# A change to a kernel

A Trainium2 kernel in raw Bass. Each change is traced through the code before it is run; then its result is given, and at the end why.

## The inputs

From the reference program:

~~~python
D_MODEL = 1024
BATCH = 1
SEQ = 256
DEPTH = 4
N_MIXERS = 3
SB_HEADS = 16
SB_HEAD_DIM = D_MODEL // SB_HEADS
SB_BLOCK = 128
SSD_EXPAND = 2
SSD_D_INNER = SSD_EXPAND * D_MODEL
SSD_HEAD_DIM = 64
SSD_HEADS = SSD_D_INNER // SSD_HEAD_DIM
SSD_GROUPS = 8
SSD_HPG = SSD_HEADS // SSD_GROUPS
SSD_STATE = 128
SSD_CONV = 4
SSD_CHUNK = 128
SSD_CONV_DIM = SSD_D_INNER + 2 * SSD_GROUPS * SSD_STATE
SSD_IN_DIM = SSD_D_INNER + SSD_CONV_DIM + SSD_HEADS
SSD_NORM_GROUP = SSD_D_INNER // SSD_GROUPS
SC_WIDTH = 3
D_FF = 2816
RMS_EPS = 1e-6
N_SB_LAYERS = (DEPTH + 2) // 3
N_SSD_LAYERS = (DEPTH + 1) // 3
N_SC_LAYERS = DEPTH // 3
kernel_name = "hybrid_sb_ssd_shortconv_macaron"
_drawn_inputs = setup_inputs
def setup_inputs(seed: int = 0) -> dict:
    key = jax.random.key(seed)
    ks = jax.random.split(key, 24)
    f32 = jnp.float32
    def wn(k, shape, fan_in):
        return jax.random.normal(k, shape, f32) * (fan_in ** -0.5)
    def gain(k, shape):
        return 1.0 + 0.01 * jax.random.normal(k, shape, f32)
    dt0 = jnp.exp(jax.random.uniform(ks[14], (N_SSD_LAYERS, SSD_HEADS), f32)
                  * (np.log(0.1) - np.log(0.001)) + np.log(0.001))
    dt_bias = dt0 + jnp.log(-jnp.expm1(-dt0))
    return {
        "x": jax.random.normal(ks[0], (BATCH, SEQ, D_MODEL), f32),
        "ffn1_norm": gain(ks[1], (DEPTH, D_MODEL)),
        "ffn1_w_gu": wn(ks[2], (DEPTH, D_MODEL, 2 * D_FF), D_MODEL),
        "ffn1_w_down": wn(ks[3], (DEPTH, D_FF, D_MODEL), D_FF),
        "mix_norm": gain(ks[4], (DEPTH, D_MODEL)),
        "ffn2_norm": gain(ks[5], (DEPTH, D_MODEL)),
        "ffn2_w_gu": wn(ks[6], (DEPTH, D_MODEL, 2 * D_FF), D_MODEL),
        "ffn2_w_down": wn(ks[7], (DEPTH, D_FF, D_MODEL), D_FF),
        "sb_w_qkv": wn(ks[8], (N_SB_LAYERS, D_MODEL, 3 * D_MODEL), D_MODEL),
        "sb_w_o": wn(ks[9], (N_SB_LAYERS, D_MODEL, D_MODEL), D_MODEL),
        "ssd_w_in": wn(ks[10], (N_SSD_LAYERS, D_MODEL, SSD_IN_DIM), D_MODEL),
        "ssd_conv_w": wn(ks[11], (N_SSD_LAYERS, SSD_CONV, SSD_CONV_DIM), SSD_CONV),
        "ssd_conv_b": 0.01 * jax.random.normal(ks[12], (N_SSD_LAYERS, SSD_CONV_DIM), f32),
        "ssd_dt_bias": dt_bias,
        "ssd_a_log": jnp.log(jax.random.uniform(ks[15], (N_SSD_LAYERS, SSD_HEADS), f32, 1.0, 16.0)),
        "ssd_d": gain(ks[16], (N_SSD_LAYERS, SSD_HEADS)),
        "ssd_norm": gain(ks[17], (N_SSD_LAYERS, SSD_D_INNER)),
        "ssd_w_out": wn(ks[18], (N_SSD_LAYERS, SSD_D_INNER, D_MODEL), SSD_D_INNER),
        "sc_w_in": wn(ks[19], (N_SC_LAYERS, D_MODEL, 3 * D_MODEL), D_MODEL),
        "sc_conv_w": wn(ks[20], (N_SC_LAYERS, SC_WIDTH, D_MODEL), SC_WIDTH),
        "sc_w_out": wn(ks[21], (N_SC_LAYERS, D_MODEL, D_MODEL), D_MODEL),
        "final_norm": gain(ks[22], (D_MODEL,)),
    }
def setup_inputs(seed=0):
    import zlib
    import numpy as np
    out = dict(_drawn_inputs(seed))
    spreads = {}
    factors = {'ffn1_norm': 5.483,
     'mix_norm': 2.973,
     'ffn2_norm': 7.427,
     'ssd_conv_b': 26.811,
     'ssd_d': 64.0,
     'ssd_norm': 56.256,
     'final_norm': 31.819}
    for name, (base, spread) in spreads.items():
        noise = np.random.default_rng([zlib.crc32(name.encode()), seed]).standard_normal(out[name].shape)
        drawn = base * np.exp(spread * noise) if base else spread * noise
        out[name] = __import__('jax').numpy.asarray(drawn.astype(out[name].dtype))
    for name, factor in factors.items():
        out[name] = (out[name] * factor).astype(out[name].dtype)
    return out
~~~

## The kernel

This version passes the check below. Parts that the changes do not touch are left out, as marked.

~~~python
from contextlib import ExitStack
import concourse.bass as bass
from concourse import mybir
F32 = mybir.dt.float32
F32R = mybir.dt.float32r
ACT = mybir.ActivationFunctionType
ALU = mybir.AluOpType
P = 128
SEQ, D, DFF = 256, 1024, 2816
HALVES = SEQ // P
KD = D // P
NB = D // 512
QUARTERS = NB * HALVES
FFN_W = 256
GROUPS = DFF // FFN_W
# ... lines 16 to 18 left out
SSD_IN, SSD_INNER, SSD_G, SSD_HPG, SSD_P, SSD_N = 6176, 2048, 8, 4, 64, 128
SSD_HEADS = SSD_G * SSD_HPG
# ... lines 21 to 27 left out
PHASES = [("ffn", 0, 0), ("attention", 0, 0), ("ffn", 0, 1),
# ... lines 29 to 32 left out
def at(value, step=None, per_step=0):
    return value if step is None else step * per_step + value
def build_trunk(nc, x, ffn1_norm, ffn1_w_gu, ffn1_w_down, mix_norm, ffn2_norm, ffn2_w_gu,
# ... lines 36 to 38 left out
    base, total = [], 0
    for kind, _, _ in PHASES:
# ... lines 41 to 49 left out
        return before(p, attention=1, ssd=1, conv=1)
    def raw_base(p):
        return before(p, ssd=3 * SSD_G, conv=2 * KD)
    def chan_base(p):
        return before(p, ssd=4 * SSD_G, conv=KD)
    def tap_base(p):
        return before(p, ssd=3 * 4 * SSD_G, conv=SC_W * KD)
    def src_base(p):
        return before(p, ssd=SSD_G, conv=KD)
    def mt_base(p):
        return before(p, attention=4, ssd=SSD_G, conv=KD)
    def mtp_base(p):
        return before(p, attention=4, ssd=SSD_G)
    def ssd_chunk(g, c):
        return (2 * g, 2 * g + 1, SSD_INNER // P + g, SSD_INNER // P + SSD_G + g)[c]
    def out_blocks(kind):
        return {"attention": (12, 2), "ssd": (25, 4), "conv": (16, 2)}[kind]
    def rows(w, r0, nr, c0, nc_):
        return w[r0:r0 + nr * P, c0:c0 + nc_].rearrange("(k p) c -> p k c", p=P)
    def mixer_block(kind, index, i):
        if kind == "attention":
            wqkv, wo = sb_w_qkv[index], sb_w_o[index]
            if i < 4:
                n, kh = divmod(i, 2)
                return [(0, 512, 4, 512, rows(wqkv, 512 * kh, 4, 2 * D + 512 * n, 512))]
            if i < 12:
# ... lines 76 to 82 stand in the diff
            if i == 0:
                return [(0, SSD_HEADS, KD, SSD_HEADS, rows(win, 0, KD, SSD_IN - SSD_HEADS, SSD_HEADS))]
            if i < 9:
                n, kh = divmod(i - 1, 2)
                return [(0, 512, 4, 512, rows(win, 512 * kh, 4, 512 * n, 512))]
            if i < 25:
                g, kh = divmod(i - 9, 2)
                b0 = 2 * SSD_INNER
# ... lines 91 to 104 stand in the diff
        kind, i = PHASES[p][0], n - base[p]
        if kind == "ssd" and i == 0:
            return KD * SSD_HEADS
        return 4 * 3 * P if kind == "conv" and i < 16 else BLOCK
    loaded, so_far = [], [0] * STAGE_SLOTS
    for p, (kind, _, index) in enumerate(PHASES):
        for i in range(BLOCKS[kind]):
            n = base[p] + i
# ... lines 113 to 123 left out
    with ctx:
        ctx.enter_context(nc.allow_non_contiguous_dma(reason="parameter rows"))
        def sb(name, shape, dt=F32):
            return ctx.enter_context(nc.sbuf_tensor(name, shape, dt))
        def sem(name):
            return ctx.enter_context(nc.semaphore(name))
# ... lines 130 to 135 left out
        ht_hi = sb("ht_hi", [P, 2, SEQ], F32R)
        ht_lo = sb("ht_lo", [P, 2, SEQ], F32R)
        mt_hi = sb("mt_hi", [P, 2 * KD, SEQ], F32R)
        mt_lo = sb("mt_lo", [P, 2 * KD, SEQ], F32R)
# ... lines 140 to 185 left out
        xd = area(2 * 256).rearrange("p (h c) -> p h c", h=2)
# ... lines 187 to 190 left out
        y_sb = area(2 * 256).rearrange("p (h c) -> p h c", h=2)
        yg = area(2 * 256).rearrange("p (h c) -> p h c", h=2)
        c_sb = area(2 * SEQ, True).rearrange("p (b t) -> p b t", b=2)
        ch = area(2 * SEQ).rearrange("p (b t) -> p b t", b=2)
        u_sb = area(2 * SEQ).rearrange("p (b t) -> p b t", b=2)
        bu = area(2 * SEQ).rearrange("p (b t) -> p b t", b=2)
# ... lines 197 to 203 left out
        yss = sb("yss", [P, 2])
        yms = sb("yms", [P, 4])
        yrstd = sb("yrstd", [P, 2])
        bank = [ctx.enter_context(nc.psum_tensor(f"bank{i}", [P, 512], F32)) for i in range(8)]
        up = bank[4:6]
        tb = bank[6:8]
        def acc(i):
            return bank[i]
# ... lines 212 to 214 left out
        block_used = sem("block_used")
# ... lines 216 to 224 left out
        acc_ready = sem("acc_ready")
# ... lines 226 to 239 left out
        ht_lo_done = sem("ht_lo_done")
        mt_ps = sem("mt_ps")
        mt_src = sem("mt_src")
        mt_hi_done = sem("mt_hi_done")
        mt_lo_done = sem("mt_lo_done")
        v_ps, v_done = sem("v_ps"), sem("v_done")
        qk_ps, qk_done = sem("qk_ps"), sem("qk_done")
# ... lines 247 to 253 left out
        raw_ps, tap_first, tap_done, chan_done = sem("raw_ps"), sem("tap_first"), sem("tap_done"), sem("chan_done")
        tok_ps, tok_act, tok_dve = sem("tok_ps"), sem("tok_act"), sem("tok_dve")
        xdt_done = sem("xdt_done")
# ... lines 257 to 262 stand in the diff
            if i == 3:
                eng.wait_ge(block_used, base[p + 1])
# ... lines 265 to 272 stand in the diff
            kind, layer, which = PHASES[p]
            first = 4 * KD if kind != "ffn" else gain_of[("ffn", which)]
            return first + KD * layer
# ... lines 276 to 339 left out
        def _(pool):
# ... lines 341 to 360 left out
            pool.affine_select(out=bar[:, :], in_=bar[:, :], compare_op=ALU.is_gt, fill=-1e30,
                               base=0, pattern=[[1, P]], channel_multiplier=-1).then_inc(const_done, 1)
# ... lines 363 to 384 left out
        def _(act):
            def split(n, step=None):
                if n >= total:
                    return
                s, q, c = n % STAGE_SLOTS, n % SPLIT_SLOTS, block_columns(n)
                act.wait_ge(stage_in[s], at(loaded[n], step, 2 * LOOP_BLOCKS // STAGE_SLOTS * 16))
                if n >= SPLIT_SLOTS:
                    act.wait_ge(block_used, at(n - SPLIT_SLOTS + 1, step, LOOP_BLOCKS))
                act.activation(w_hi[q][:, 0:c], stage[s][:, 0:c], ACT.Copy).then_inc(hi_done, 1)
            def entry(p):
                kind = PHASES[p][0] if p < n_phases else None
                def square(i):
# ... lines 397 to 401 left out
                    act.activation(squares[:, i, :], x_res[:, h, 512 * n:512 * (n + 1)], ACT.Square,
                                   accum_out=ss[:, i:i + 1]).then_inc(sq_done, 1)
                def x_hi(i):
                    h, n = i % 2, i // 2
                    act.wait_ge(xg_done, QUARTERS * p + i + 1)
                    act.activation(xt_hi[:, 4 * n:4 * (n + 1), h * P:(h + 1) * P],
                                   xg[:, i, :].rearrange("p (k t) -> p k t", k=4),
                                   ACT.Copy).then_inc(xt_hi_done, 1)
# ... lines 410 to 413 left out
                else:
                    for i in range(QUARTERS):
                        square(i)
                    if kind is not None:
                        for i in range(QUARTERS):
                            x_hi(i)
            def ffn(p):
                f = nth("ffn", p)
# ... lines 422 to 428 stand in the diff
                    for h in range(HALVES):
                        if h == 0:
                            act.wait_ge(half0_done, at(G + 1, step, 2))
                        else:
                            act.wait_ge(block_used, at(blk_b(p, g) + 1, step, LOOP_BLOCKS))
# ... lines 434 to 452 left out
            def attention(p):
# ... lines 454 to 491 left out
                for j in range(4):
                    split(b0 + 8 + 2 * j)
                    for m in range(HEADS_PER_J):
# ... lines 495 to 503 left out
                        act.activation(z_ln[:, h % 2, :], z_exp[:, h % 2, :], ACT.Ln, bias=1.0).then_inc(ln_done, 1)
                        if j >= 1 and m == 0:
# ... lines 506 to 512 stand in the diff
                            qk_copy(j + 1, 2 * m - 3)
# ... lines 514 to 520 stand in the diff
                split(b0 + 2)
                act.add_instruction(mybir.InstLoadActFuncSet(
                    act_func_set_id=LOG_EXP_SET, name=nc.get_next_instruction_name(),
                    engine=mybir.EngineType.Activation))
                def small_vectors():
                    act.wait_ge(cum2_ps, 1)
                    act.activation(acum[:, :], tb[1][:, 0:CH], ACT.Copy).then_inc(dt_act, 1)
# ... lines 528 to 559 left out
                def conv_first(g, c):
# ... lines 561 to 563 left out
                    else:
                        act.wait_ge(block_used, b0 + 11 + 2 * g)
                    if g >= 1:
                        act.wait_ge(chan_done, chan_base(p) + 4 * (g - 1) + c + 1)
                    t = TAPS + (SSD_CONV - 1) * (SSD_CONV_DIM // P) + k
                    act.activation(chan[:, c, :], bank[c][:, 0:SEQ], ACT.Identity,
                                   bias=par[:, CBIAS + k:CBIAS + k + 1], scale=par[:, t:t + 1]).then_inc(tap_first, 1)
# ... lines 571 to 581 stand in the diff
                    act.activation(mt_hi[:, 2 * g:2 * g + 2, :], yg[:, :, :], ACT.Copy).then_inc(mt_hi_done, 1)
                split(b0 + 12)
# ... lines 584 to 608 stand in the diff
                split(b0 + 2)
                for j in range(KD):
                    b = j % 2
                    split(b0 + 3 + 2 * j)
                    act.wait_ge(raw_ps, raw_base(p) + 2 * j + 1)
                    act.activation(c_sb[:, b, :], bank[3 * b][:, 0:SEQ], ACT.Copy).then_inc(chan_done, 1)
                    act.wait_ge(tap_done, tap_base(p) + 3 * j + 1)
                    t = SCTAPS + (SC_W - 1) * KD + j
                    act.activation(u_sb[:, b, :], ch[:, b, :], ACT.Copy, scale=par[:, t:t + 1]).then_inc(tap_first, 1)
                    act.wait_ge(mt_src, src_base(p) + j + 1)
                    act.activation(mt_hi[:, j, :], bu[:, b, :], ACT.Copy).then_inc(mt_hi_done, 1)
                    if j < KD - 1:
# ... lines 621 to 627 left out
            act.activation(par[:, :], tb[0][:, 0:N_NORM + N_TAP + N_REST], ACT.Copy).then_inc(par_sb, 1)
# ... lines 629 to 633 left out
        def _(dve):
            def split(n, step=None):
                if n >= total:
                    return
                s, q, c = n % STAGE_SLOTS, n % SPLIT_SLOTS, block_columns(n)
                dve.wait_ge(hi_done, at(n + 1, step, LOOP_BLOCKS))
                dve.tensor_tensor(w_lo[q][:, 0:c], stage[s][:, 0:c], w_hi[q][:, 0:c].bitcast(F32),
                                  ALU.subtract).then_inc(lo_done, 1)
# ... lines 642 to 650 left out
            def entry(p):
# ... lines 652 to 662 left out
                def lo(i):
# ... lines 664 to 685 left out
                for h in range(HALVES):
# ... lines 687 to 690 left out
                    else:
                        dve.tensor_scalar(xn[:, h, :], x_res[:, h, :], rstd[:, h:h + 1], None,
                                          ALU.mult).then_inc(xn_done, 1)
                if kind is not None:
                    gain(0)
                    gain(1)
                    lo(0)
                    gain(2)
                    lo(1)
                    gain(3)
                    lo(2)
                    lo(3)
            def ffn(p):
                f = nth("ffn", p)
# ... lines 705 to 712 stand in the diff
                        dve.wait_ge(silu_done, at(2 * G + h + 1, step, 4))
                        dve.scalar_tensor_tensor(hid[:, h, :], up[h][:, FFN_W:2 * FFN_W], rstd[:, h:h + 1],
                                                 sg[:, h, :], ALU.mult, ALU.mult).then_inc(gated, 1)
                def group(g, step=None):
                    if g >= 1:
                        split(base[p] + 3 * g + 1, step)
                        hidden_lo(g - 1, step)
                    split(base[p] + 3 * g + 2, step)
# ... lines 721 to 730 left out
            def attention(p):
# ... lines 732 to 742 left out
                def o_lo(j):
                    dve.wait_ge(mt_hi_done, mt_base(p) + j + 1)
                    dve.tensor_tensor(mt_lo[:, 2 * j:2 * j + 2, :], tb[0][:, :].rearrange("p (j t) -> p j t", j=2),
                                      mt_hi[:, 2 * j:2 * j + 2, :].bitcast(F32), ALU.subtract).then_inc(mt_lo_done, 1)
                for j in range(4):
                    split(b0 + 8 + 2 * j)
                    for m in range(HEADS_PER_J):
# ... lines 750 to 756 left out
                        dve.wait_ge(sp_step, HEADS * 2 * a + 2 * h + 1)
                        diag = softplus[:, h % 2, :].rearrange("p (b c) -> p b c", b=3)[:, 0:3:2, :]
                        dve.tensor_tensor(diag, diag, keep[:, :].unsqueeze(1).to_broadcast([P, 2, P]),
# ... lines 760 to 770 stand in the diff
                dve.wait_ge(semaphore, value)
            def ssd(p):
                b0 = base[p]
# ... lines 774 to 777 left out
                dve.wait_ge(block_used, b0 + 1)
                dve.wait_ge(bc_in, 48)
                dve.tensor_tensor(pair(row(0)), pair(tb[0][:, 0:CH]), both(dt_bias_bc[:, :]), ALU.add).then_inc(dt_dve, 1)
# ... lines 781 to 808 left out
                def taps(g, c):
                    k = ssd_chunk(g, c)
                    dve.wait_ge(tap_first, chan_base(p) + 4 * g + c + 1)
                    for i in range(1, SSD_CONV):
                        t = TAPS + (SSD_CONV - 1 - i) * (SSD_CONV_DIM // P) + k
                        dve.scalar_tensor_tensor(chan[:, c, i:SEQ], bank[c][:, 0:SEQ - i], par[:, t:t + 1],
                                                 chan[:, c, i:SEQ], ALU.mult, ALU.add).then_inc(tap_done, 1)
                        dve.wait_ge(tap_done, tap_base(p) + 3 * (4 * g + c) + i)
                def y_gain(g):
                    dve.wait_ge(mt_ps, mtp_base(p) + g + 1)
                    dve.tensor_tensor(yg[:, :, :], tb[0][:, :].rearrange("p (c t) -> p c t", c=2),
                                      by_column(par[:, YNORM + 2 * g:YNORM + 2 * g + 2], SEQ),
                                      ALU.mult).then_inc(mt_src, 1)
                def y_lo(g):
                    dve.wait_ge(mt_hi_done, mt_base(p) + g + 1)
                    dve.tensor_tensor(mt_lo[:, 2 * g:2 * g + 2, :], yg[:, :, :],
                                      mt_hi[:, 2 * g:2 * g + 2, :].bitcast(F32), ALU.subtract).then_inc(mt_lo_done, 1)
                def heads(v):
                    return v.rearrange("p (r d) -> p r d", r=SSD_HPG)
                for c in range(4):
                    taps(0, c)
# ... lines 830 to 837 stand in the diff
                        x_tok = heads(tb[0][:, 256 * h:256 * (h + 1)])
                        col = SSD_HEADS * h + h0
                        last = dve.tensor_tensor(heads(xdt[:, h, :]), x_tok,
                                                 by_column(dts[:, 6, col:col + SSD_HPG], SSD_P), ALU.mult)
# ... lines 842 to 844 left out
                    dve.tensor_tensor(heads(x_end), heads(xdt[:, 0, :]),
                                      by_column(to_end[:, h0:h0 + SSD_HPG], SSD_P), ALU.mult).then_inc(tok_dve, 1)
                    dve.wait_ge(tok_act, g + 1)
                    dve.tensor_tensor(cb[:, :, :], tb[1][:, 0:256].rearrange("p (c l) -> p c l", c=2),
                                      upper[:, :].unsqueeze(1).to_broadcast([P, 2, P]), ALU.mult).then_inc(tok_dve, 1)
# ... lines 850 to 861 stand in the diff
                    dve.tensor_tensor(heads(y_sb[:, 1, :]), heads(up[1][:, 256:512]),
                                      by_column(e_off[:, h0:h0 + SSD_HPG], SSD_P), ALU.mult).then_inc(y_step, 1)
                    chain(y_step, 5 * g + 3, dve.tensor_tensor(xd[:, 1, :], up[0][:, 256:512], xd[:, 1, :], ALU.add))
                    chain(y_step, 5 * g + 4, dve.tensor_tensor(y_sb[:, 1, :], y_sb[:, 1, :], xd[:, 1, :], ALU.add))
                    dve.wait_ge(y_act, 3 * g + 1)
                    dve.tensor_tensor(y_sb[:, :, :], y_sb[:, :, :], z_sb[:, :, 256 * g:256 * (g + 1)],
                                      ALU.mult).then_inc(y_step, 1)
                    if g < SSD_G - 1:
                        taps(g + 1, 3)
                    dve.wait_ge(y_rstd, g + 1)
                    for h in range(HALVES):
                        dve.tensor_scalar(y_sb[:, h, :], y_sb[:, h, :], yrstd[:, h:h + 1], None,
# ... lines 874 to 880 stand in the diff
                split(b0 + 2)
                for j in range(KD):
                    b = j % 2
                    split(b0 + 3 + 2 * j)
                    dve.wait_ge(raw_ps, raw_base(p) + 2 * j + 2)
                    dve.wait_ge(chan_done, chan_base(p) + j + 1)
                    dve.tensor_tensor(ch[:, b, :], bank[3 * b + 1][:, 0:SEQ], c_sb[:, b, :], ALU.mult).then_inc(tap_done, 1)
                    dve.wait_ge(tap_first, chan_base(p) + j + 1)
                    for i in range(1, SC_W):
                        t = SCTAPS + (SC_W - 1 - i) * KD + j
                        dve.scalar_tensor_tensor(u_sb[:, b, i:SEQ], ch[:, b, 0:SEQ - i], par[:, t:t + 1],
                                                 u_sb[:, b, i:SEQ], ALU.mult, ALU.add).then_inc(tap_done, 1)
                        dve.wait_ge(tap_done, tap_base(p) + 3 * j + i + 1)
                    dve.wait_ge(block_used, b0 + 2 * j + 2)
                    dve.tensor_tensor(bu[:, b, :], bank[3 * b + 2][:, 0:SEQ], u_sb[:, b, :], ALU.mult).then_inc(mt_src, 1)
                    dve.wait_ge(mt_hi_done, mt_base(p) + j + 1)
                    dve.tensor_tensor(mt_lo[:, j, :], bu[:, b, :], mt_hi[:, j, :].bitcast(F32),
                                      ALU.subtract).then_inc(mt_lo_done, 1)
                    if j < KD - 1:
                        split(b0 + 4 + 2 * j)
                for i in range(18, 22):
# ... lines 902 to 906 left out
            for p, (kind, _, _) in enumerate(PHASES):
# ... lines 908 to 911 left out
        def _(pe):
            def products(out_, stationary, moving, start, stop):
                pe.matmul(out_, stationary[0], moving[0], start=start, stop=False)
                pe.matmul(out_, stationary[0], moving[1], start=False, stop=False)
                return pe.matmul(out_, stationary[1], moving[0], start=False, stop=stop)
            def block_in(n, step=None):
                pe.wait_ge(lo_done, at(n + 1, step, LOOP_BLOCKS))
            def w_pair(n, c0, cols):
                q = n % SPLIT_SLOTS
                return w_hi[q][:, c0:c0 + cols], w_lo[q][:, c0:c0 + cols]
            def x_pair(k, t0=0, tokens=SEQ):
                return xt_hi[:, k, t0:t0 + tokens], xt_lo[:, k, t0:t0 + tokens]
            def transpose_entry(p, i):
# ... lines 925 to 938 left out
                for k in range(4):
                    mm = pe.transpose(tb[i % 2][:, k * P:(k + 1) * P],
                                      src[:, h, 512 * n + k * P:512 * n + (k + 1) * P], ident[:, :])
                mm.then_inc(xt_ps, 1)
            def entry_early(p, i):
                if p < n_phases and PHASES[p][0] == "ffn" and i >= 2:
                    transpose_entry(p, i - 2)
# ... lines 946 to 949 left out
            def ffn(p):
                f = nth("ffn", p)
                def gate_up(g, kh, step=None):
                    G = GROUPS * f + g
                    n = (blk_a, blk_b)[kh](p, g)
                    block_in(n, step)
                    for h in range(HALVES):
                        if g == 0:
                            pe.wait_ge(xt_lo_done, QUARTERS * p + 2 * kh + h + 1)
                        if kh == 0 and G >= 1:
                            pe.wait_ge(gated, at(2 * (G - 1) + h + 1, step, 4))
                        for k in range(4):
                            mm = products(up[h][:, :], x_pair(4 * kh + k, h * P, P), w_pair(n, 512 * k, 512),
                                          start=kh == 0 and k == 0, stop=kh == 1 and k == 3)
                        if kh == 1 and h == 0:
                            mm.then_inc(half0_done, 1)
                    mm.then_inc(block_used, 1)
                def hidden_t(g, step=None):
                    G = GROUPS * f + g
                    pe.wait_ge(gated, at(2 * G + 2, step, 4))
                    for j in range(2):
                        for h in range(HALVES):
# ... lines 972 to 987 stand in the diff
                        if i == 3:
                            mm.then_inc(block_used, 1)
                        if g == GROUPS - 1:
                            entry_early(p + 1, i)
                def group(g, step=None):
                    gate_up(g, 0, step)
# ... lines 994 to 1000 stand in the diff
                with pe.Fori(0, (LOOP_TO - LOOP_FROM) // 2) as step:
# ... lines 1002 to 1030 stand in the diff
                                  start=kh == 0 and k == 0, stop=kh == 1 and k == 3)
                if signal is not None:
                    mm.then_inc(signal, 1)
            def attention(p):
                a, b0 = nth("attention", p), base[p]
                pe.wait_ge(xt_lo_done, QUARTERS * (p + 1))
                for nb in range(NB):
                    for kh in range(2):
                        n = b0 + 2 * nb + kh
                        block_in(n)
                        for h in range(HALVES):
                            for k in range(4):
                                mm = products(bank[4 + 2 * nb + h][:, :], x_pair(4 * kh + k, h * P, P),
# ... lines 1044 to 1079 left out
                def values(h):
# ... lines 1081 to 1092 left out
                    mm = pe.matmul(o(1), w[:, SEQ:SEQ + P], v(1), start=False, stop=True)
                    if m == HEADS_PER_J - 1:
                        mm.then_inc(o_ps, 1)
                def o_transpose(j):
                    pe.wait_ge(o_done, 4 * a + j + 1)
                    if j >= 1:
                        pe.wait_ge(mt_lo_done, mt_base(p) + j)
                    for c in range(2):
                        for h in range(HALVES):
                            mm = pe.transpose(tb[0][:, c * SEQ + h * P:c * SEQ + (h + 1) * P],
                                              o_sb[:, h, c * P:(c + 1) * P], ident[:, :])
                    mm.then_inc(mt_ps, 1)
                for s in range(8):
                    qk_slice(0, s)
                for j in range(4):
                    for m in range(HEADS_PER_J):
# ... lines 1109 to 1114 stand in the diff
                        if j >= 1 and m == 1:
                            o_transpose(j - 1)
                        if j < 3:
                            qk_slice(j + 1, 2 * m + 1)
                        if h >= 1:
                            values(h - 1)
# ... lines 1121 to 1127 stand in the diff
                block_in(b0)
                for h in range(HALVES):
                    for k in range(KD):
                        mm = products(tb[0][:, SSD_HEADS * h:SSD_HEADS * (h + 1)], x_pair(k, h * P, P),
                                      w_pair(b0, SSD_HEADS * k, SSD_HEADS), start=k == 0, stop=k == KD - 1)
                mm.then_inc(block_used, 1)
                def z_block(nb):
                    for kh in range(2):
                        n = b0 + 1 + 2 * nb + kh
                        block_in(n)
                        for h in range(HALVES):
                            if kh == 0 and nb >= 1:
                                pe.wait_ge(zz_done, 2 * (nb - 1) + h + 1)
                            for k in range(4):
                                mm = products(up[h][:, :], x_pair(4 * kh + k, h * P, P), w_pair(n, 512 * k, 512),
# ... lines 1143 to 1146 left out
                for nb in range(4):
# ... lines 1148 to 1155 left out
                    for s in range(4 * nb, 4 * nb + 4):
# ... lines 1157 to 1161 left out
                        for r in range(SSD_HPG):
                            col = SSD_HEADS * c + SSD_HPG * g + r
                            mm = pe.matmul(tb[s % 2][:, r * P:(r + 1) * P],
                                           dts[:, 0, col:col + 1].to_broadcast([P, P]), upper[:, :],
                                           start=True, stop=True)
                        mm.then_inc(seg_ps, 1)
                def xbc_slice(g, s):
                    kh, c = divmod(s, 4)
                    n = b0 + 9 + 2 * g + kh
                    if c == 0:
                        block_in(n)
                    if kh == 0 and g >= 1:
                        pe.wait_ge(tap_done, tap_base(p) + 3 * (4 * (g - 1) + c + 1))
                    by_channel(n, kh, c, 512, bank[c][:, 0:SEQ],
# ... lines 1176 to 1184 stand in the diff
                            mm = pe.transpose(tb[0][:, 256 * h + P * c:256 * h + P * (c + 1)],
                                              chan[:, c, h * P:(h + 1) * P], ident[:, :])
                    mm.then_inc(tok_ps, 1)
                    for c in range(2):
                        pe.matmul(tb[1][:, c * P:(c + 1) * P], chan[:, 2, c * P:(c + 1) * P],
                                  chan[:, 3, c * P:(c + 1) * P], start=True, stop=True)
                    pe.transpose(tb[1][:, 256:384], chan[:, 2, 0:P], ident[:, :]).then_inc(tok_ps, 1)
                def diagonal(g):
                    pe.wait_ge(tok_act, g + 1)
                    pe.wait_ge(tok_dve, 4 * g + 1)
                    if g >= 1:
                        pe.wait_ge(y_step, 5 * (g - 1) + 3)
# ... lines 1197 to 1204 left out
                                      xdt[:, c, SSD_P * r:SSD_P * (r + 1)], start=True, stop=True)
                def carried(g):
                    pe.wait_ge(hp_done, g + 1)
# ... lines 1208 to 1213 stand in the diff
                                              y_sb[:, h, c * P:(c + 1) * P], ident[:, :])
                    mm.then_inc(mt_ps, 1)
# ... lines 1216 to 1242 stand in the diff
                for j in range(KD):
                    if j >= 2:
                        pe.wait_ge(mt_src, src_base(p) + j - 1)
                    for kh in range(2):
                        n = b0 + 2 * j + kh
                        block_in(n)
                        for c in range(3):
                            by_channel(n, kh, c, 3 * P, bank[3 * (j % 2) + c][:, 0:SEQ],
                                       block_used if c == 2 else (raw_ps if kh == 1 else None))
                out_projection(p)
            pe.wait_ge(const_done, 5)
            pe.wait_ge(par_in, 16 * 7)
            for t, n_rows, c0 in ((0, N_NORM, 0), (1, N_TAP, N_NORM), (2, N_REST, N_NORM + N_TAP)):
                mm = pe.transpose(tb[0][:, c0:c0 + n_rows], par_rows[0:n_rows, t, :], ident[0:n_rows, 0:n_rows])
            mm.then_inc(par_ps, 1)
            pe.wait_ge(par_sb, 1)
            for p, (kind, _, _) in enumerate(PHASES):
                entry_rest(p)
                {"ffn": ffn, "attention": attention, "ssd": ssd, "conv": conv_mixer}[kind](p)
# ... lines 1262 to 1278 left out
~~~

## The check

Each version is built for the chip and then run in the instruction-level simulator with its race detector on. The run must end, and the outputs must be finite and agree with the reference within bounds. A version can fail by a data race, a semaphore race, a deadlock, NaN or inf, wrong values, a read of memory that it has not written, or a refusal by the build. The simulator fills memory that was never written with NaN and refuses most reads of bytes that still belong to an earlier tile. The race detector takes semaphore waits and drains, with what follows from them, as order. Queue order serves between TensorE's matmuls and transposes, except in the row-tile case below; on another engine it does not order a compute instruction's write after an earlier compute instruction's read, whatever the distance. It also counts as data races, when nothing orders them, two engines on one PSUM bank and 32-partition quadrant, reads included; two matmuls from different row tiles of one tiling mode into one bank and quadrant; and two Pool instructions in which different Q7 cores both read or both write the same 16 partitions, the cores being counted from each operand's start partition. A wait on an engine's compute instruction covers its earlier compute instructions. Most reads of SBUF or PSUM bytes last written under another tensor's name are refused, padding included.

## Change 1, to the kernel above

~~~diff
--- before.py
+++ after.py
@@ -76,7 +76,7 @@
                 j, kh = divmod(i - 4, 2)
                 return [(0, 256, 4, 512, rows(wqkv, 512 * kh, 4, 256 * j, 256)),
                         (256, 256, 4, 512, rows(wqkv, 512 * kh, 4, D + 256 * j, 256))]
-            n, kh = divmod(i - 12, 2)
+            kh, n = divmod(i - 12, NB)
             return [(0, 512, 4, 512, rows(wo, 512 * kh, 4, 512 * n, 512))]
         if kind == "ssd":
             win, wout = ssd_w_in[index], ssd_w_out[index]
@@ -91,14 +91,14 @@
                 return [(0, 256, 4, 512, rows(win, 512 * kh, 4, SSD_INNER + 256 * g, 256)),
                         (256, 128, 4, 512, rows(win, 512 * kh, 4, b0 + P * g, P)),
                         (384, 128, 4, 512, rows(win, 512 * kh, 4, b0 + SSD_G * SSD_N + P * g, P))]
-            n, kq = divmod(i - 25, 4)
+            kq, n = divmod(i - 25, NB)
             return [(0, 512, 4, 512, rows(wout, 512 * kq, 4, 512 * n, 512))]
         win, wout = sc_w_in[index], sc_w_out[index]
         if i < 16:
             j, kh = divmod(i, 2)
             return [(P * s, P, 4, 3 * P, rows(win, 512 * kh, 4, D * c + P * j, P))
                     for s, c in enumerate((1, 2, 0))]
-        n, kh = divmod(i - 16, 2)
+        kh, n = divmod(i - 16, NB)
         return [(0, 512, 4, 512, rows(wout, 512 * kh, 4, 512 * n, 512))]
     def block_columns(n):
         p = max(q for q in range(n_phases) if base[q] <= n)
@@ -257,6 +257,10 @@
         wdec_done, hp_ps, hp_done, y_ps = sem("wdec_done"), sem("hp_ps"), sem("hp_done"), sem("y_ps")
         y_step, y_act, y_pool, y_rstd, y_done = sem("y_step"), sem("y_act"), sem("y_pool"), sem("y_rstd"), sem("y_done")
         block = ctx.enter_context(nc.Block())
+        def hidden_pair(g):
+            if g == GROUPS - 1:
+                return mt_hi[:, 0:2, :], mt_lo[:, 0:2, :]
+            return ht_hi[:, :, :], ht_lo[:, :, :]
         gain_of = {("ffn", 0): 0, ("ffn", 1): 2 * 4 * KD}
         def acc_wait(eng, p, i):
             kind = PHASES[p][0]
@@ -265,8 +269,7 @@
             elif kind == "ffn":
                 eng.wait_ge(acc_ready, before(p, ffn=3, attention=2, ssd=2, conv=2) + i + 1)
             elif i == 1:
-                first, nk = out_blocks(kind)
-                eng.wait_ge(block_used, base[p] + first + nk)
+                eng.wait_ge(block_used, base[p + 1] - 1)
             else:
                 eng.wait_ge(acc_ready, before(p, ffn=3, attention=2, ssd=2, conv=2) + i // 2 + 1)
         def gains(p):
@@ -422,7 +425,7 @@
                 def hidden_hi(g, step=None):
                     G = GROUPS * f + g
                     act.wait_ge(ht_ps, at(G + 1, step, 2))
-                    act.activation(ht_hi[:, :, :], tb[0][:, :].rearrange("p (j t) -> p j t", j=2),
+                    act.activation(hidden_pair(g)[0], tb[0][:, :].rearrange("p (j t) -> p j t", j=2),
                                    ACT.Copy).then_inc(ht_hi_done, 1)
                 def silu(g, step=None):
                     G = GROUPS * f + g
@@ -506,7 +509,7 @@
                             o_copy(j - 1)
                         if j >= 1 and m == 1:
                             o_hi(j - 1)
-                        if j < 3 and m == 2:
+                        if m == 2:
                             split(b0 + 9 + 2 * j)
                         if j < 3 and m >= 2:
                             qk_copy(j + 1, 2 * m - 4)
@@ -514,7 +517,7 @@
                 attend(HEADS - 1)
                 o_copy(3)
                 o_hi(3)
-                for i in (15, 16, 17):
+                for i in (16, 17):
                     split(b0 + i)
             def ssd(p):
                 b0 = base[p]
@@ -571,11 +574,18 @@
                 def conv_silu(g, c):
                     act.wait_ge(tap_done, tap_base(p) + 3 * (4 * g + c + 1))
                     act.activation(chan[:, c, :], chan[:, c, :], ACT.Silu).then_inc(chan_done, 1)
+                def y_squares(g):
+                    act.wait_ge(y_step, 5 * (g + 1))
+                    for h in range(HALVES):
+                        act.activation(xd[:, h, :], y_sb[:, h, :], ACT.Square,
+                                       accum_out=yss[:, h:h + 1]).then_inc(y_act, 1)
                 def conv_group(g):
                     for c in range(4):
                         conv_first(g, c)
                         if c >= 1:
                             conv_silu(g, c - 1)
+                        if c == 3 and g >= 1:
+                            y_squares(g - 1)
                     conv_silu(g, 3)
                 def y_hi(g):
                     act.wait_ge(mt_src, src_base(p) + g + 1)
@@ -584,25 +594,22 @@
                 conv_group(0)
                 for g in range(SSD_G):
                     split(b0 + 13 + 2 * g)
-                    if g >= 1:
-                        y_hi(g - 1)
                     act.wait_ge(tok_ps, 2 * g + 2)
                     act.activation(b_tok, tb[1][:, 256:384], ACT.Copy).then_inc(tok_act, 1)
                     z = z_sb[:, :, 256 * g:256 * (g + 1)]
                     if g == 0:
                         act.wait_ge(zz_done, 8)
                     act.activation(z, z, ACT.Silu).then_inc(y_act, 1)
+                    split(b0 + 14 + 2 * g)
                     act.wait_ge(hp_ps, g + 1)
                     act.activation(h_prev, up[1][:, 0:256], ACT.Copy).then_inc(hp_done, 1)
+                    if g >= 1:
+                        y_hi(g - 1)
                     if g < SSD_G - 1:
-                        split(b0 + 14 + 2 * g)
                         conv_group(g + 1)
-                    act.wait_ge(y_step, 5 * (g + 1))
-                    for h in range(HALVES):
-                        act.activation(xd[:, h, :], y_sb[:, h, :], ACT.Square,
-                                       accum_out=yss[:, h:h + 1]).then_inc(y_act, 1)
+                y_squares(SSD_G - 1)
                 y_hi(SSD_G - 1)
-                for i in range(28, 35):
+                for i in range(29, 35):
                     split(b0 + i)
             def conv_mixer(p):
                 b0 = base[p]
@@ -705,8 +712,9 @@
                 def hidden_lo(g, step=None):
                     G = GROUPS * f + g
                     dve.wait_ge(ht_hi_done, at(G + 1, step, 2))
-                    dve.tensor_tensor(ht_lo[:, :, :], tb[0][:, :].rearrange("p (j t) -> p j t", j=2),
-                                      ht_hi[:, :, :].bitcast(F32), ALU.subtract).then_inc(ht_lo_done, 1)
+                    hi, lo = hidden_pair(g)
+                    dve.tensor_tensor(lo, tb[0][:, :].rearrange("p (j t) -> p j t", j=2),
+                                      hi.bitcast(F32), ALU.subtract).then_inc(ht_lo_done, 1)
                 def gate(g, step=None):
                     G = GROUPS * f + g
                     for h in range(HALVES):
@@ -760,11 +768,11 @@
                                           ALU.mult).then_inc(sp_done, 1)
                         if j >= 1 and m == 1:
                             o_lo(j - 1)
-                        if j < 3 and m == 2:
+                        if m == 2:
                             split(b0 + 9 + 2 * j)
                 weigh(HEADS - 1)
                 o_lo(3)
-                for i in (15, 16, 17):
+                for i in (16, 17):
                     split(b0 + i)
             def chain(semaphore, value, instruction):
                 instruction.then_inc(semaphore, 1)
@@ -830,8 +838,6 @@
                 for g in range(SSD_G):
                     split(b0 + 12) if g == 0 else None
                     split(b0 + 13 + 2 * g)
-                    if g >= 1:
-                        y_gain(g - 1)
                     h0 = SSD_HPG * g
                     dve.wait_ge(tok_ps, 2 * g + 1)
                     for h in range(HALVES):
@@ -850,12 +856,16 @@
                     for h in range(HALVES):
                         dve.tensor_tensor(heads(xd[:, h, :]), heads(tb[0][:, 256 * h:256 * (h + 1)]),
                                           by_column(d_bc[:, h0:h0 + SSD_HPG], SSD_P), ALU.mult).then_inc(tok_dve, 1)
+                    split(b0 + 14 + 2 * g)
+                    if g >= 1:
+                        y_gain(g - 1)
+                    if g < SSD_G - 1:
+                        taps(g + 1, 0)
                     if g >= 1:
                         y_lo(g - 1)
                     if g < SSD_G - 1:
-                        split(b0 + 14 + 2 * g)
-                        for c in range(3):
-                            taps(g + 1, c)
+                        taps(g + 1, 1)
+                        taps(g + 1, 2)
                     dve.wait_ge(y_ps, g + 1)
                     dve.wait_ge(tok_dve, 4 * (g + 1))
                     dve.tensor_tensor(y_sb[:, 0, :], up[0][:, 0:256], xd[:, 0, :], ALU.add).then_inc(y_step, 1)
@@ -874,7 +884,7 @@
                                           ALU.mult).then_inc(y_done, 1)
                 y_gain(SSD_G - 1)
                 y_lo(SSD_G - 1)
-                for i in range(28, 35):
+                for i in range(29, 35):
                     split(b0 + i)
             def conv_mixer(p):
                 b0 = base[p]
@@ -972,16 +982,18 @@
                             mm = pe.transpose(tb[0][:, j * SEQ + h * P:j * SEQ + (h + 1) * P],
                                               hid[:, h, j * P:(j + 1) * P], ident[:, :])
                     mm.then_inc(ht_ps, 1)
-                def down(g, step=None):
+                def down(g, step=None, quarters=range(QUARTERS)):
                     G = GROUPS * f + g
                     n = blk_d(p, g)
-                    block_in(n, step)
-                    pe.wait_ge(ht_lo_done, at(G + 1, step, 2))
-                    for i in range(QUARTERS):
+                    if quarters[0] == 0:
+                        block_in(n, step)
+                        pe.wait_ge(ht_lo_done, at(G + 1, step, 2))
+                    hi, lo = hidden_pair(g)
+                    for i in quarters:
                         h, nb = i % 2, i // 2
                         for j in range(2):
                             t = (slice(None), j, slice(h * P, (h + 1) * P))
-                            mm = products(acc(i)[:, :], (ht_hi[t], ht_lo[t]), w_pair(n, D * j + 512 * nb, 512),
+                            mm = products(acc(i)[:, :], (hi[t], lo[t]), w_pair(n, D * j + 512 * nb, 512),
                                           start=g == 0 and j == 0, stop=g == GROUPS - 1 and j == 1)
                         if g == GROUPS - 1 and i < 3:
                             mm.then_inc(acc_ready, 1)
@@ -994,7 +1006,11 @@
                     if g >= 1:
                         hidden_t(g - 1, step)
                     gate_up(g, 1, step)
-                    if g >= 1:
+                    if g == GROUPS - 1:
+                        down(g - 1, step, range(2))
+                        hidden_t(g)
+                        down(g - 1, step, range(2, QUARTERS))
+                    elif g >= 1:
                         down(g - 1, step)
                 for g in range(LOOP_FROM):
                     group(g)
@@ -1002,29 +1018,29 @@
                     for g in (LOOP_FROM, LOOP_FROM + 1):
                         group(g, step)
                 group(GROUPS - 1)
-                hidden_t(GROUPS - 1)
                 down(GROUPS - 1)
-            def out_projection(p):
+            def out_part(p, kq, nb, h):
                 kind = PHASES[p][0]
                 first, nk = out_blocks(kind)
-                count = {"attention": 4, "ssd": SSD_G, "conv": KD}[kind]
-                pe.wait_ge(mt_lo_done, mt_base(p) + count)
-                for nb in range(NB):
-                    for kq in range(nk):
-                        n = base[p] + first + nk * nb + kq
-                        block_in(n)
+                n, i = base[p] + first + NB * kq + nb, 2 * nb + h
+                if h == 0:
+                    block_in(n)
+                    pe.wait_ge(mt_lo_done, mt_base(p) + (4 if kind == "conv" else 2) * (kq + 1))
+                for k in range(4):
+                    t = (slice(None), 4 * kq + k, slice(h * P, (h + 1) * P))
+                    mm = products(acc(i)[:, :], (mt_hi[t], mt_lo[t]), w_pair(n, 512 * k, 512),
+                                  start=kq == 0 and k == 0, stop=kq == nk - 1 and k == 3)
+                if h == 1:
+                    mm.then_inc(block_used, 1)
+                elif kq == nk - 1:
+                    mm.then_inc(acc_ready, 1)
+                if kq == nk - 1:
+                    entry_early(p + 1, i)
+            def out_projection(p, from_kq=0):
+                for kq in range(from_kq, out_blocks(PHASES[p][0])[1]):
+                    for nb in range(NB):
                         for h in range(HALVES):
-                            i = 2 * nb + h
-                            for k in range(4):
-                                t = (slice(None), 4 * kq + k, slice(h * P, (h + 1) * P))
-                                mm = products(acc(i)[:, :], (mt_hi[t], mt_lo[t]), w_pair(n, 512 * k, 512),
-                                              start=kq == 0 and k == 0, stop=kq == nk - 1 and k == 3)
-                            if h == 1:
-                                mm.then_inc(block_used, 1)
-                            elif kq == nk - 1:
-                                mm.then_inc(acc_ready, 1)
-                            if kq == nk - 1:
-                                entry_early(p + 1, i)
+                            out_part(p, kq, nb, h)
             def by_channel(n, kh, c, width, out_, signal):
                 for k in range(4):
                     mm = products(out_, w_pair(n, width * k + P * c, P), x_pair(4 * kh + k),
@@ -1109,6 +1125,10 @@
                         h = HEADS_PER_J * j + m
                         if j < 3:
                             qk_slice(j + 1, 2 * m)
+                        else:
+                            if m == 0:
+                                pe.wait_ge(qk_done, 4 * (4 * a + 4))
+                            out_part(p, 0, m // 2, m % 2)
                         scores(h)
                         if h >= 1:
                             cumulate(h - 1)
@@ -1121,7 +1141,7 @@
                 cumulate(HEADS - 1)
                 values(HEADS - 1)
                 o_transpose(3)
-                out_projection(p)
+                out_projection(p, 1)
             def ssd(p):
                 b0 = base[p]
                 pe.wait_ge(xt_lo_done, QUARTERS * (p + 1))
@@ -1176,9 +1196,9 @@
                                block_used if c == 3 else (raw_ps if kh == 1 else None))
                 def to_tokens(g):
                     pe.wait_ge(chan_done, chan_base(p) + 4 * (g + 1))
-                    if g >= 1:
-                        pe.wait_ge(mt_src, src_base(p) + g)
-                    else:
+                    if g >= 2:
+                        pe.wait_ge(mt_src, src_base(p) + g - 1)
+                    elif g == 0:
                         pe.wait_ge(seg_done, SSD_HPG * 2 * SSD_G)
                     for h in range(HALVES):
                         for c in range(2):
@@ -1208,6 +1228,7 @@
                     pe.matmul(up[1][:, 256:512], chan[:, 3, P:SEQ], h_prev, start=True, stop=True).then_inc(y_ps, 1)
                 def y_transpose(g):
                     pe.wait_ge(y_done, 2 * (g + 1))
+                    pe.wait_ge(tok_dve, 4 * min(g + 2, SSD_G))
                     for c in range(2):
                         for h in range(HALVES):
                             mm = pe.transpose(tb[0][:, c * SEQ + h * P:c * SEQ + (h + 1) * P],
@@ -1216,27 +1237,25 @@
                 for s in range(8):
                     xbc_slice(0, s)
                 for g in range(SSD_G):
-                    nxt = g + 1 < SSD_G
-                    for s in range(2):
-                        if nxt:
-                            xbc_slice(g + 1, s)
+                    def stream(slices):
+                        for s in slices:
+                            if g + 1 < SSD_G:
+                                xbc_slice(g + 1, s)
+                            elif s % 2 == 0:
+                                i = s // 2
+                                pe.wait_ge(tap_done, tap_base(p) + 3 * (4 * g + i + 1))
+                                out_part(p, 0, i // 2, i % 2)
+                    stream((0, 1, 2))
+                    to_tokens(g)
+                    stream((3, 4))
                     if g >= 1:
                         y_transpose(g - 1)
-                    if nxt:
-                        xbc_slice(g + 1, 2)
-                    to_tokens(g)
-                    for s in (3, 4):
-                        if nxt:
-                            xbc_slice(g + 1, s)
                     diagonal(g)
-                    for s in (5, 6):
-                        if nxt:
-                            xbc_slice(g + 1, s)
+                    stream((5, 6))
                     carried(g)
-                    if nxt:
-                        xbc_slice(g + 1, 7)
+                    stream((7,))
                 y_transpose(SSD_G - 1)
-                out_projection(p)
+                out_projection(p, 1)
             def conv_mixer(p):
                 b0 = base[p]
                 pe.wait_ge(xt_lo_done, QUARTERS * (p + 1))
~~~

### Trace

1. The hunks in order.
 - `mixer_block`: output weights become kq-major, `divmod(i - first, NB)`, for attention (first 12), ssd (25) and conv (16).
 - `hidden_pair(g)`: group 10 uses `mt_hi/mt_lo[:, 0:2, :]` in place of `ht_*`.
 - `acc_wait`, i == 1: waits for `block_used` at `base[p + 1] - 1`.
 - ACT and DVE ffn: `hidden_hi` and `hidden_lo` go through `hidden_pair`.
 - ACT and DVE attention: `split(b0 + 15)` moves into j = 3, m = 2; the tail is 16, 17.
 - ACT ssd: `y_squares` moves into `conv_group`, `y_hi` moves after `h_prev`, and `split(b0 + 14 + 2g)` moves earlier.
 - DVE ssd: `y_gain` moves after the `xd` products, and `y_lo` sits between taps 0 and 1.
 - PE ffn: `down(9)` is split around `hidden_t(10)`.
 - PE: `out_part` and `out_projection(p, from_kq)` go kq-major, waiting `mt_lo_done` per kq, into banks 0–3.
 - PE attention: four `out_part` calls at j = 3 behind `qk_done`.
 - PE ssd: `to_tokens` now precedes `y_transpose(g - 1)`, `tb[0]` gets new waits, and four `out_part` calls run in g = 7.

2. Weight order. Attention i = 12..15 gives (kq, n) = (0,0), (0,1), (1,0), (1,1). `out_part` takes `n = base + first + NB * kq + nb`, which is the same order. ssd 25..32 and conv 16..19 agree too. The final block for nb = 0 is `base[p+1] - 2`, so `block_used >= base[p+1] - 1` covers acc(1). `acc_ready` still rises twice, at h = 0 of the last kq. These close.

3. FFN group 10. `down(9, range(2))` waits for `ht_lo_done` of group 9, so both readers of `tb[0]` have finished before `hidden_t(10)` overwrites it. `hidden_hi(10)` writes `mt_hi[:, 0:2]`, while the rest of `down(9)` reads `ht_*`; the buffers differ. Older `mt_*` readers are PE matmuls queued before the transpose that raises `ht_ps`, and the wait on it covers them. `hidden_lo(10)` inherits this through `ht_hi_done`. `quarters[0]` is 2 in the second call, whose waits were already met, and i == 3 raises `block_used` once. A later mixer writes `mt_hi` only after a later PE signal. The buffers are F32R like `ht_*`, with the same shape. This closes.

4. Attention, j = 3. m = 0 runs `out_part(p, 0, 0, 0)`: `qk_done >= 16(a + 1)` covers the copies out of banks 0–3, and `mt_lo_done >= mt_base + 2` comes from `o_lo(1)`, executed at j = 2. Columns 0..3 are exactly j = 0, 1. Block b0+12 was split at j = 2's start and b0+13 at j = 2, m = 2. `SPLIT_SLOTS` is not printed; 3 is the value that fits the printed phase handovers. With 3, `split(b0 + 15)` needs b0+12 used, which m = 1 provides. The banks of `scores` and `cumulate` are left out, but `qk_slice` already occupied banks 0–3 beside them. No fault appears.

5. SSD, `tb[0]`. The order is now `to_tokens(g)`, then `y_transpose(g-1)`. Can tokens overwrite data still being read? For g >= 2, `mt_src >= src_base + g - 1` means `y_gain(g-2)` has read the earlier transposes. For g = 1 there is no such wait, but `chan_done` for group 1 follows `taps(1, 3)`, queued on DVE after the `xd` reads of g = 0. `y_transpose(g-1)` waits `tok_dve >= 4(g+1)`; the printed increments are x_end, cb and two xd, which make 4 per g. `y_transpose(7)` waits `y_done` 16, later than `y_gain(6)` on DVE. Ordered.

6. SSD, cycles. In iteration g, ACT does b_tok, z, split(14+2g), `h_prev`, `y_hi(g-1)`, `conv_group(g+1)`. split(14+2g) needs block b0+11+2g, used by slice 3, which PE runs before `y_transpose` and `diagonal`. DVE finishes `xd` before waiting for `mt_ps`, so `y_transpose(g-1)` gets its `tok_dve`. `y_gain(g-1)` then frees `y_hi`, which frees `conv_first(g+1, 0)` and `taps(g+1, 0)`. `y_squares(g)` waits `y_step` 5(g+1), issued on DVE before `taps(g+1, 3)`; DVE's wait on `y_rstd` comes after those taps. `y_act` still runs z, square, square. No cycle. `xd` and `yss` stay ordered through `y_step` and `y_rstd`.

7. SSD, g = 7. `out_part` for i = 0..3 waits `tap_done` of `taps(7, i)`, so DVE has left bank i, and ACT has too, because `taps` follows `tap_first`. Blocks 25 and 26 were split in iteration 6. split(28) needs block 25, used at s = 2. kq = 3 waits `mt_lo_done` 8. Closes.

8. Conv receives no explicit guard for its banks. `by_channel` writes `bank[3 * (j % 2) + c]`: j = 6 uses banks 0, 1, 2 and j = 7 uses banks 3, 4, 5. `out_part` then writes banks 0..3. The old `out_projection` first waited for `mt_lo_done >= mt_base + 8`, after all reads of j = 6 and 7. The new kq = 0 waits only for `(4 if kind == "conv" else 2) * (kq + 1)` = 4, meaning j = 0..3. Does something else hold PE?

9. Banks 0–2: `block_in(b0 + 16)` needs `lo_done >= b0 + 17`. DVE issues `split(b0 + 16)` at the end of j = 6 (`split(b0 + 4 + 2 * j)`), after that trip's reads of banks 1 and 2. DVE had also waited for `chan_done` of j = 6, which covers ACT's read of bank 0. So acc(0), acc(1) and acc(2) are protected.

10. Bank 3: the j = 7 reader is ACT, `act.activation(c_sb[:, b, :], bank[3 * b][:, 0:SEQ], ...)` with b = 1, after `raw_ps >= raw_base + 15`. PE reaches acc(3) in `out_part(p, 0, 1, 1)`; h = 1 has no wait. The preceding h = 0 call has `block_in(b0 + 17)`, satisfied by DVE's `split(b0 + 3 + 2 * j)` at the start of j = 7. That needs only ACT's `split(b0 + 17)`, which ACT issues before its bank 3 copy. The final in-loop `mt_src` wait on PE (j = 7) is `src_base + 6`, which is j = 5. `mt_lo_done` 4 is earlier still. Thus no chain runs from ACT's bank 3 copy to PE's overwrite of bank 3.

11. Could timing hide this? PE has many matmuls between `raw_ps` and acc(3), so the copy probably ends first and the values may be right. Between two engines the detector takes only waits and drains as order, and engines are independent queues. The Trainium skill's PSUM page calls for semaphore guards by bank and quadrant. The read and the `start=True` write touch the same columns 0..255 of bank 3 on all partitions. The wait that would cover it, `mt_lo_done` 8, stands at kq = 1, after the write.

12. Weighing. FFN, attention and ssd close on their printed waits. Conv is in the phases (`N_SC_LAYERS` is 1), and its bank 3 pair is unordered on every schedule. No build refusal or hang was found ahead of it. The forecast is a data race between ACT's read of bank 3 at j = 7 and PE's first output-projection write to acc(3).

Verdict before the run: it fails with a data race (chance of passing: 5 in 100).

### Result

The version failed with a data race.

~~~text
PsumBankConflict: PSUM bank conflict (core 0): PE WRITE(bank3) and the earlier Activation READ(bank3) both use PSUM bank 3, partitions 0-31, and nothing orders them: the earlier instruction is Activation instruction #719 and engine PE is only synchronized with Activation instructions through #718.
Prior Instruction I-2942 : ACT Activation wait:S[raw_ps]>=39 out=[dt.float32@arena_set+256:[[16000, 128], [1, 256]]] in=[dt.float32@bank3_set:[[512, 128], [1, 256]], 0, 1, 0] func=ActivationFunctionType.Copy  update:S[chan_done]++1
Current Instruction I-11295 :  PE Matmult out=[dt.float32@bank3_set:[[512, 128], [1, 512]]] in=[dt.float32r@w_hi0_set:[[2048, 128], [1, 512]], dt.float32r@mt_hi_set+128:[[4096, 128], [1, 128]]] start_tensor_calc=True stop_tensor_calc=False tile_size=(128, 128) tile_position=(0, 0) 
~~~

## Trying a fix

Step 10 found this fault. Activation #719 is the `c_sb` copy at j = 7, since `raw_ps` 39 is 24 + 15. The PE write is `out_part(p, 0, 1, 1)`, columns 0..127 of `mt_hi`. `chan_done` at `chan_base(p) + KD` supplies the missing order.

~~~diff
--- before.py
+++ after.py
@@ -1269,4 +1269,5 @@
                             by_channel(n, kh, c, 3 * P, bank[3 * (j % 2) + c][:, 0:SEQ],
                                        block_used if c == 2 else (raw_ps if kh == 1 else None))
+                pe.wait_ge(chan_done, chan_base(p) + KD)
                 out_projection(p)
             pe.wait_ge(const_done, 5)
~~~

Conv raises `chan_done` once per j, on the copy itself, so `chan_base(p) + KD` covers the bank 3 read. The copy needs `raw_ps` of j = 7, already issued by PE, and a split of b0 + 17, whose slot is freed by blocks PE has used; no cycle appears. Banks 0 to 2 stay covered as in step 9. A later fault hidden in the next ffn or attention is the remaining risk, though earlier phases of those kinds raised none. Chance of passing: 91 in 100.

The patched version passed the check.

The pass confirms that the missing link was from ACT's j = 7 copy to PE. The patch cures the fault and keeps kq = 0 ahead of `mt_lo_done` 8. It also holds back acc(0) to acc(2), which did not need it. By the printed waits, the same wait just before `out_part(p, 0, 1, 1)` would order the pair; that placement was not run. "columns 0..127 of `mt_hi`" is false: the offset of 128 is channel block 0, tokens 128 to 255. The freed-slot claim rested on `SPLIT_SLOTS`, which is not printed; the pass shows only that no deadlock followed. The patched version was not run on a chip.

## Why change 1 failed

The rule comes from the check: accesses by two engines to one PSUM bank and 32-partition quadrant must be ordered, reads included. In the passing kernel, `pe.wait_ge(mt_lo_done, mt_base(p) + count)`, with a count of 8 for conv, preceded every output matmul.

On a chip the PSUM page makes simultaneous access a real collision error with wrong data. Here 12 matmuls separate PE's last wait from the write, but no wait orders the write after ACT's copy, so an actual overlap is not excluded; it was not run.

The trace in hindsight. Steps 8 to 10 decided it, and they hold. Step 3 is wrong to name only PE matmuls as the older readers of `mt_*`: DVE's subtractions, as in `o_lo` and `y_lo`, read `mt_hi` too. Its closure stands, because PE waited for their `mt_lo_done` (for `hidden_lo(10)` of an earlier ffn, its `ht_lo_done`) before the transposes that raise `ht_ps`. Step 4 rested on a guess, `SPLIT_SLOTS` as 3, and on unprinted `scores` and `cumulate` banks. The race message itself settles only the bank 3 pair in conv; the patched version, which keeps the FFN, attention and ssd changes, supports the trace's closures there under the check.

To carry over. When one wait for all inputs is split into a wait per part, check which other accesses the full count also ordered, and follow each accumulator bank to its last reader by another engine.
